# A change to a kernel

A Trainium2 kernel in raw Bass. Each change is traced through the code before it is run; then its result is given, and at the end why.

## The inputs

From the reference program:

~~~python
D_MODEL = 2048
BATCH = 1
SEQ = 256
DEPTH = 2
N_MIXERS = 2
POOL_WINDOWS = (2, 4, 8, 16)
N_POOL_GROUPS = 4
POOL_GROUP_DIM = D_MODEL // N_POOL_GROUPS
ATTN_PATTERNS = ((128, 1), (512, 4), (2048, 16))
N_ATTN_GROUPS = 3
HEAD_DIM = 128
N_SLOTS = 8
GROUP_WIDTH = N_SLOTS * HEAD_DIM
QKV_WIDTH = 3 * N_ATTN_GROUPS * GROUP_WIDTH
BLOCK = 128
N_TOTAL_HEADS = N_ATTN_GROUPS * N_SLOTS
D_FF = 4 * D_MODEL
LN_EPS = 1e-5
DEEPNORM_ALPHA = (2 * DEPTH) ** 0.25
DEEPNORM_BETA = (8 * DEPTH) ** -0.25
N_POOL_LAYERS = (DEPTH + 1) // 2
N_ATTN_LAYERS = DEPTH // 2
DEPTH_2 = 1
MIX_WIDTH = D_MODEL
SSM_WIDTH = MIX_WIDTH // 2
SSM_GROUP = 16
SSM_GROUPS = SSM_WIDTH // SSM_GROUP
SSM_STATE = 64
DT_MIN = 1e-3
DT_MAX = 1e-1
QK_NOPE_DIM = 128
QK_ROPE_DIM = 64
V_HEAD_DIM = 128
MLA_WIDTH = MIX_WIDTH - SSM_WIDTH
MLA_HEADS = MLA_WIDTH // V_HEAD_DIM
Q_LORA_RANK = D_MODEL // 4
KV_LORA_RANK = D_MODEL // 8
ROPE_THETA = 10000.0
Q_BLOCK = 128
CONV_WIDTH = 3
RMS_EPS = 1e-6
def setup_inputs(seed=0):
    out = dict(first_inputs(seed))
    for name, value in second_inputs(seed + 1).items():
        if name != "x":
            out[name + "_2"] = value
    return out
def setup_inputs(seed=0):
    import zlib
    import numpy as np
    out = dict(_drawn_inputs(seed))
    spreads = {}
    factors = {'attn_norm_w_2': 3.322,
     'ssm_lambda_re_2': 200.0,
     'ssm_lambda_im_2': 32.088,
     'ssm_log_dt_2': 35.856,
     'ssm_b_re_2': 44.576,
     'ssm_b_im_2': 45.088,
     'ssm_c_re_2': 44.448,
     'ssm_c_im_2': 44.68,
     'ssm_b_glu_2': 3.357}
    for name, (base, spread) in spreads.items():
        noise = np.random.default_rng([zlib.crc32(name.encode()), seed]).standard_normal(out[name].shape)
        drawn = base * np.exp(spread * noise) if base else spread * noise
        out[name] = __import__('jax').numpy.asarray(drawn.astype(out[name].dtype))
    for name, factor in factors.items():
        out[name] = (out[name] * factor).astype(out[name].dtype)
    return out
~~~

## The kernel

This version passes the check below. Parts that the changes do not touch are left out, as marked.

~~~python
from contextlib import ExitStack
import concourse.bass as bass
from concourse import mybir
F32 = mybir.dt.float32
F32R = mybir.dt.float32r
I32 = mybir.dt.int32
ALU = mybir.AluOpType
ACT = mybir.ActivationFunctionType
AX = mybir.AxisListType
P = 128
T = 256
D = 2048
# ... lines 13 to 16 left out
SLOTS = 4
CW = 2048
# ... lines 19 to 36 left out
STAGES = (("pool_in", 4), ("pool_group", 1), ("pool_out", 4), ("mlp0", 32), ("attn", 24), ("attn_out", 2),
          ("mlp1", 32), ("mixer", 11), ("ffn", 33))
QUAD, N_QUADS = {}, 0
for _name, _n in STAGES:
    QUAD[_name] = N_QUADS
    N_QUADS += _n
BLOCK, _b = {}, 0
for _name, _n in (("pool_in", 4), ("pool_group", 4), ("mlp0", 16), ("mlp1", 16), ("proj", 4), ("ffn", 22)):
    BLOCK[_name] = _b
    _b += _n
UNITS, _u = {}, 4
for _name, _n in (("pool_out", 4), ("mlp0", 64), ("attn_out", 4), ("mlp1", 64), ("ffn", 44)):
    UNITS[_name] = _u
    _u += 2 * _n
TAIL, _t = {}, 0
for _name, _n in (("pool_out", 1), ("mlp0", 4), ("attn_out", 2), ("mlp1", 4), ("out_mla", 2), ("ffn", 4)):
    TAIL[_name] = _t
    _t += _n
HIDDEN = {"mlp0": 0, "mlp1": FF // HID, "ffn": 2 * FF // HID}
WIDE = {"mlp0": 0, "mlp1": FF // P, "ffn": 2 * FF // P}
ROWED = {"mix0": 0, "mix1": 1, "attn2": 2, "ffn2": 3}
ROWED_IN = {"mix0": 0, "mlp0": 0, "mix1": 0, "attn2": 2, "ffn2": 0}
FEATURES = (("pool_scale", DT), ("ln_mix_g", 2 * DT), ("ln_mix_b", 2 * DT), ("ln_mlp_g", 2 * DT), ("ln_mlp_b", 2 * DT),
            ("attn_norm_w_2", DT), ("ffn_norm_w_2", DT), ("ssm_d_2", 8), ("ssm_b_glu_2", 8),
            ("mla_q_norm_w_2", 4), ("mla_kv_norm_w_2", 2), ("ssm_out_norm_w_2", 8), ("mla_out_norm_w_2", 8),
            ("ffn_conv_w_2", 3 * 2 * FF2 // P), ("ffn_conv_b_2", 2 * FF2 // P))
FEAT, N_FEAT = {}, 0
for _name, _n in FEATURES:
    FEAT[_name] = N_FEAT
    N_FEAT += _n
CONSTS = (("ident", P), ("causal", 384), ("slope", 24), ("twin", P),
          ("count", 4 * PAD), ("freq", 1), ("turns", 1), ("quarter", 1), ("right", 1), ("sign", 1), ("ln_eps", 1), ("rms_eps", 1))
# ... lines 69 to 72 left out
LO0, _l = {}, 0
for _name, _n in (("mix0", 8), ("mlp0", 8), ("mix1", 8), ("attn2", 8), ("q", 1), ("kv", 1), ("mla", 8), ("ffn2", 8)):
    LO0[_name] = _l
    _l += _n
TOKEN = {c: i for i, c in enumerate([("mix0", 0), ("mix0", 1), ("mlp0", 0), ("mlp0", 1), ("mix1", 0), ("mix1", 1), ("mlp1", 0), ("attn2", 0),
                                     ("mlp1", 1), ("attn2", 1), ("ffn2", 0), ("ffn2", 1), ("final", 0), ("final", 1)])}
VARIANCE = {c: i for i, c in enumerate(c for c in TOKEN if c[0] != "attn2")}
TURNED = {n: i for i, n in enumerate(("mix0", "mlp0", "mix1", "attn2", "ffn2"))}
GAIN = {"mix0": ("ln_mix_g", 0, "ln_mix_b", 0), "mlp0": ("ln_mlp_g", 0, "ln_mlp_b", 0), "mix1": ("ln_mix_g", DT, "ln_mix_b", DT),
        "attn2": ("attn_norm_w_2", 0, None, 0), "ffn2": ("ffn_norm_w_2", 0, None, 0)}
TURNED_IN = {n: ((0, 1, 2, 3), (4, 5, 6, 7)) for n in TURNED}
TURNED_IN["attn2"] = ((2, 3, 0, 1), (4, 5, 6, 7))
TURNED_IN["ffn2"] = ((0, 1, 4, 5), (2, 3, 6, 7))
ROWS = {n: i for i, n in enumerate(("mix0_g", "mix0_b", "mlp0_g", "mlp0_b", "mix1_g", "mix1_b", "mlp1_g", "mlp1_b", "final_g"))}
# ... lines 87 to 102 left out
PLACE = {c: (QUAD["mixer"] + i // SLOTS, i % SLOTS) for i, c in enumerate(MIXER)}
# ... lines 104 to 112 left out
    def settle(self):
        if self.it is None:
            self.eng.wait_ge(self.sem, self.n)
        else:
            self.eng.wait_ge(self.sem, self.it * self.per + self.n)
# ... lines 118 to 123 left out
def build(nc, x_t, x_rows, gain_rows, weights, ssm_compact, ssm_skip, features, consts, dist_table, ssm_lam, positions, out):
    with ExitStack() as ctx:
# ... lines 126 to 133 left out
        row_mv = sb("row_mv", [P, 2, 2])
        row_std = sb("row_std", [P, 2])
        row_rstd = sb("row_rstd", [P, 2])
# ... lines 137 to 156 left out
        whi = sb("whi", [P, SLOTS, CW], F32R)
        wlo = sb("wlo", [P, SLOTS, CW], F32R)
        resid = sb("resid", [P, 2, D])
# ... lines 160 to 163 left out
        xhi, xlo = x_pair[:, :, 0], x_pair[:, :, 1]
        x_in = at("x_in", 32, [P, DT, T])
        y_x = at("y_x", 48, [P, 4, 4, P])
        staged_at = {"mix0": 68, "mix1": 84, "attn2": 58, "ffn2": 72}
# ... lines 168 to 170 left out
        row_at = {"mix0_g": 40, "mix0_b": 60, "mlp0_g": 78, "mlp0_b": 78, "mix1_g": 40, "mix1_b": 60, "mlp1_g": 68, "mlp1_b": 76,
                  "final_g": 76}
        row = {n: at("row_" + n, k, [P, D]) for n, k in row_at.items()}
# ... lines 174 to 236 left out
        ps = ctx.enter_context(nc.psum_tensor("ps", [P, 8, 512], F32))
# ... lines 238 to 243 left out
        def wait_used(eng, q, s=SLOTS - 1):
            eng.wait_ge(chunk_used, q * SLOTS + (SLOTS + s + 1))
# ... lines 246 to 255 left out
        hi_ready, lo_ready, chunk_used = sem("hi_ready"), sem("lo_ready"), sem("chunk_used")
# ... lines 257 to 262 left out
        tail_done, tok_var, tok_std, tok_xc, tok_turned, tok_y, x_scaled, row_used = (
            sem(n) for n in ("tail_done", "tok_var", "tok_std", "tok_xc", "tok_turned", "tok_y", "x_scaled", "row_used"))
        rows_landed = {n: sem("rows_landed_" + n) for n in ("mix0", "mlp0", "mix1", "mlp1", "final")}
        rows_biased, rows_squared, first_rstd = sem("rows_biased"), sem("rows_squared"), sem("first_rstd")
# ... lines 267 to 270 left out
        rows_made, rows_staged, rows_turned = sem("rows_made"), sem("rows_staged"), sem("rows_turned")
# ... lines 272 to 275 left out
        norm_sq, norm_var, norm_std, norm_y, norm_hi, norm_lo = (
            sem(n) for n in ("norm_sq", "norm_var", "norm_std", "norm_y", "norm_hi", "norm_lo"))
# ... lines 278 to 308 left out
        def row_block(a, tt, nb):
            return a[:, tt, 512 * nb:512 * nb + 512]
# ... lines 311 to 324 left out
        def scan_steps(eng, step, tmp, first, n, j0, j1):
            pairs = slice(first, first + n)
# ... lines 327 to 329 left out
        def scan_levels(eng, step, tmp, first, n):
            pairs = slice(first, first + n)
# ... lines 332 to 335 left out
        def scan_carry(eng, step, tmp, first, n):
            m, pairs = ROUND - 1, slice(first, first + n)
# ... lines 338 to 350 left out
        def scan_shift(eng, step, first, n):
            pairs = slice(first, first + n)
# ... lines 353 to 362 left out
        def copy_y(op, hf, n, rest):
            a, k = n // 4, n % 4
            banks, tiles = (slice(4, 6), slice(0, 4)) if hf == 0 else (slice(6, 7), slice(4, 6)) if rest else (slice(7, 8), slice(6, 8))
# ... lines 366 to 370 left out
        def _(sp):
            def load(q, s, width=CW):
                sp.wait_ge(lo_ready, q * SLOTS + (s + 1))
                sp.dma_start(raw[:, s, 0:width],
                             weights[bass.ds(q * SLOTS + s, 1), :, 0:width].rearrange("a p c -> p (a c)")).then_inc(landed[s], 16)
            xv = x_t.rearrange("(n p) t -> p n t", p=P)
            def load_piece(p, s0, s1, landed_):
                c = slice(512 * p, 512 * p + 512)
# ... lines 379 to 397 left out
            def load_row(name):
                sp.dma_start(row[name][:], gain_rows[ROWS[name]].partition_broadcast(P)).then_inc(rows_landed[name[:-2]], 16)
            for p in range(3):
                sp.wait_ge(piece_lo, 4 * p + 4)
                c = slice(512 * p, 512 * p + 512)
# ... lines 403 to 410 left out
            sp.dma_start(resid[:], x_rows.rearrange("(a p) c -> p a c", p=P)).then_inc(resid_landed, 16)
            load_quads(3, QUAD["mlp0"] + 2)
# ... lines 413 to 416 left out
            load_quads(QUAD["mlp0"] + 2, QUAD["attn"])
# ... lines 418 to 425 left out
            load_quads(QUAD["attn_out"], QUAD["mlp1"] + 2)
# ... lines 427 to 429 left out
            load_row("mlp1_g")
            load_row("mlp1_b")
            load_quads(QUAD["mlp1"] + 2, QUAD["mixer"])
# ... lines 433 to 442 left out
            sp.wait_ge(norm_lo, LO0["attn2"] + 8)
# ... lines 444 to 455 left out
            load_quads(QUAD["ffn"], QUAD["ffn"] + 2)
            sp.wait_ge(norm_lo, LO0["ffn2"] + 8)
            load_row("final_g")
            load_quads(QUAD["ffn"] + 2, N_QUADS)
            ov = out.rearrange("(a p) c -> p a c", p=P)
            for h in range(2):
                c = slice(1024 * h, 1024 * h + 1024)
                sp.wait_ge(tok_y, 2 * h + 2)
                sp.dma_start(ov[:, 0, c], out_rows[:, 0, c]).then_inc(out_landed, 16)
            for nb in (1, 3):
                c = slice(512 * nb, 512 * nb + 512)
# ... lines 467 to 470 left out
        def _(act):
            step = Steps(act, act_steps)
            def hi1(q, s, width=CW):
                act.wait_ge(landed[s], q * 16 + 16)
                act.wait_ge(chunk_used, q * SLOTS + (s + 1))
                act.activation(whi[:, s, 0:width], raw[:, s, 0:width], ACT.Copy).then_inc(hi_ready, 1)
# ... lines 477 to 488 left out
            def norm_root(name):
                k = NORM[name]
                act.wait_ge(norm_lo, LO0[name])
                act.wait_ge(norm_var, k + 1)
                act.activation(std[:], norm_ps(name), ACT.Sqrt, scale=1.0 / (NORMS[k][1] * P), bias=ccol("rms_eps")).then_inc(norm_std, 1)
            def norm_high(name, dst_hi):
# ... lines 495 to 498 left out
                for p in range(PIECES[k]):
                    act.wait_ge(norm_y, t0 + p + 1)
                    act.activation(dst_hi[:, p * w:p * w + w, :], y[:, p * w:p * w + w, :], ACT.Copy).then_inc(norm_hi, 1)
            def row_sqrt(name, tt, eps):
                act.wait_ge(tok_var, VARIANCE[name, tt] + 1)
                act.activation(row_std[:, tt:tt + 1], row_mv[:, tt, 1:2], ACT.Sqrt, bias=ccol(eps)).then_inc(tok_std, 1)
            def x_piece(name, y, tt, p):
                n = 4 * tt + p
                gain, g0, bias, b0 = GAIN[name]
                if LO0[name] + n >= 4:
                    act.wait_ge(norm_lo, LO0[name] + max(0, n - 3))
                act.wait_ge(tok_turned, 8 * TURNED[name] + n + 1)
                for i in range(4):
                    k = 4 * p + i
                    o, turned_x = y[:, p, i, :], ps[:, TURNED_IN[name][tt][p], i * P:i * P + P]
                    if bias is None:
                        ins = act.activation(o, turned_x, ACT.Copy, scale=fcol(gain, g0 + k))
                    else:
                        ins = act.activation(o, turned_x, ACT.Identity, scale=fcol(gain, g0 + k), bias=fcol(bias, b0 + k))
                ins.then_inc(x_scaled, 1)
                act.wait_ge(x_scaled, 8 * TURNED[name] + n + 1)
                act.activation(xhi[:, 4 * p:4 * p + 4, tt * P:tt * P + P], y[:, p], ACT.Copy).then_inc(norm_hi, 1)
            def stage(name, tt):
                act.wait_ge(rows_made, 2 * ROWED[name] + tt + 1)
                act.activation(staged[name][:, tt, :], ps[:, ROWED_IN[name] + tt, :], ACT.Copy).then_inc(rows_staged, 1)
            def tail(name, eps, y, q, widths=(CW,) * 4, none=False):
                if name != "mlp0":
                    row_sqrt(name, 0, eps)
                if none:
                    hi1(*PLACE["none", 0], MIXER_WIDTH["none"])
                hi1(q, 0, widths[0])
                if none:
                    x_piece(name, y, 0, 0)
                    hi1(q, 1, widths[1])
                else:
# ... lines 534 to 555 left out
            def table_out(j, last=False):
# ... lines 557 to 561 left out
                for i in range(STEP):
                    rows = slice(32 * i, 32 * i + 32)
# ... lines 564 to 616 left out
            def x_high(p):
                act.wait_ge(x_landed[p], 16)
                act.activation(xhi[:, 4 * p:4 * p + 4, :], x_in[:, 4 * p:4 * p + 4, :], ACT.Copy).then_inc(x_hi_ready, 1)
            x_high(0)
            for s in range(SLOTS):
                act.wait_ge(piece_landed[min(s, 2)], 16)
                act.activation(whi[:, s, 0:512], raw[:, s, 0:512], ACT.Copy).then_inc(piece_hi, 1)
# ... lines 624 to 626 left out
            for p in range(1, 4):
                x_high(p)
                c = slice(512 * p, 512 * p + 512)
                if p < 3:
                    act.wait_ge(piece_landed[p + 2], 16)
                for s in range(SLOTS):
                    if p == 3:
                        act.wait_ge(landed[s], 16)
                    act.activation(whi[:, s, c], raw[:, s, c], ACT.Copy).then_inc(piece_hi if p < 3 else hi_ready, 1)
# ... lines 636 to 642 left out
            def scale_resid(tt):
                act.wait_ge(resid_landed, 16)
                act.mul(resid[:, tt, :], resid[:, tt, :], ALPHA).then_inc(resid_ready, 1)
# ... lines 646 to 660 left out
            def mixed_high(g):
                grp = 3 - g
                act.wait_ge(block_free, 2 + BLOCK["pool_group"] + g + 1)
                act.activation(xhi[:, 4 * grp:4 * grp + 4, :], u_pad[:, g, :, PAD:PAD + T], ACT.Copy).then_inc(y_hi, 1)
# ... lines 665 to 702 left out
            tail("mix0", "ln_eps", y_x, QUAD["mlp0"])
            mlp("mlp0", True)
            tail("mlp0", "ln_eps", y_x, QUAD["attn"], ATTN_WIDTHS[0])
# ... lines 706 to 738 left out
                for s in range(SLOTS):
                    hi1(q + 3, s, ATTN_WIDTHS[0][s] if h < N_HEADS - 1 else CW)
            for h in range(N_HEADS):
                attn_head(h)
            exps(N_HEADS - 1)
            copy_turned(N_HEADS - 1)
            copy_head(N_HEADS - 1)
            hi4(QUAD["attn_out"] + 1)
# ... lines 747 to 753 stand in the diff
                act.activation(row_std[:, tt:tt + 1], row_square[:, tt:tt + 1], ACT.Sqrt, scale=1.0 / D, bias=ccol("rms_eps")).then_inc(tok_std, 1)
            row_sqrt("mlp1", 0, "ln_eps")
            hi1(QUAD["mixer"], 0)
            hi1(QUAD["mixer"], 1)
            row_squares(0)
            square_root(0)
            act.wait_ge(first_rstd, 1)
            for nb in range(4):
                act.activation(row_block(xn, 0, nb), row_block(resid, 0, nb), ACT.Copy, scale=row_rstd[:, 0:1]).then_inc(tok_xc, 1)
            x_piece("attn2", y_x, 0, 0)
            row_sqrt("mlp1", 1, "ln_eps")
            x_piece("attn2", y_x, 0, 1)
            hi1(QUAD["mixer"], 2)
            x_piece("attn2", y_x, 0, 2)
            row_squares(1)
            square_root(1)
            hi1(QUAD["mixer"], 3)
            x_piece("attn2", y_x, 0, 3)
            for p in range(4):
                x_piece("attn2", y_x, 1, p)
# ... lines 774 to 778 left out
            def copy_u(b):
                if b == 0:
                    act.wait_ge(rows_turned, 2 * ROWED["attn2"] + 2)
# ... lines 782 to 803 left out
            stage("attn2", 0)
            hi_mixer(4, 7)
            stage("attn2", 1)
# ... lines 807 to 874 left out
            def mla_high(h):
# ... lines 876 to 878 left out
                act.activation(mla_hi[:, h, :], mla_out[:, h, :], ACT.Copy, scale=fcol("mla_out_norm_w_2", h)).then_inc(norm_hi, 1)
# ... lines 880 to 924 left out
            tail("ffn2", "rms_eps", y_x, QUAD["ffn"], none=True)
            q0, b0, h0, n = QUAD["ffn"], BLOCK["ffn"], HIDDEN["ffn"], FF2 // HID
            def conv_first(g, half_):
                act.wait_ge(tile_summed, g * 8 + (WIDE["ffn"] + 4 * half_ + 4))
# ... lines 929 to 955 left out
            hi4_first("ffn2", q0 + 1)
# ... lines 957 to 965 left out
            for nb in (0, 2):
                o = row_block(out_rows, 1, nb)
                act.activation(o, o, ACT.Copy, scale=row_rstd[:, 1:2]).then_inc(final_scaled, 1)
# ... lines 969 to 973 left out
        def _(dve):
            step = Steps(dve, dve_steps)
            def lo1(q, s, width=CW):
                dve.wait_ge(hi_ready, q * SLOTS + (s + 1))
                dve.tensor_tensor(wlo[:, s, 0:width], raw[:, s, 0:width], whi[:, s, 0:width].bitcast(F32),
                                  ALU.subtract).then_inc(lo_ready, 1)
# ... lines 980 to 986 left out
            def norm(name, gain, src, dst_hi, dst_lo):
# ... lines 988 to 994 left out
                def lo(p):
                    dve.wait_ge(norm_hi, LO0[name] + p + 1)
                    a = slice(p * w, p * w + w)
                    dve.tensor_tensor(dst_lo[:, a, :], y[:, a, :], dst_hi[:, a, :].bitcast(F32), ALU.subtract).then_inc(norm_lo, 1)
# ... lines 999 to 1025 left out
            def close_stats(tt, rms):
# ... lines 1027 to 1034 left out
                ins.then_inc(tok_var, 1)
            def open_rstd(name, tt):
                dve.wait_ge(tok_std, TOKEN[name, tt] + 1)
                step(dve.reciprocal(row_rstd[:, tt:tt + 1], row_std[:, tt:tt + 1]))
                step.settle()
# ... lines 1040 to 1048 left out
            def x_low(name, y, tt, p):
                dve.wait_ge(norm_hi, LO0[name] + 4 * tt + p + 1)
                o = slice(4 * p, 4 * p + 4), slice(tt * P, tt * P + P)
                dve.tensor_tensor(xlo[:, o[0], o[1]], y[:, p], xhi[:, o[0], o[1]].bitcast(F32), ALU.subtract).then_inc(norm_lo, 1)
            def tail(name, last, sem_, base, y, q, widths=(CW,) * 4, none=False, scale=None):
                rms, n = GAIN[name][2] is None, len(last)
                def add_last(i):
                    nb, banks, place, _ = last[i]
                    wait_used(dve, *place)
# ... lines 1058 to 1114 left out
            def lo4_first(name, out_, q):
                for s in range(SLOTS):
                    lo1(q + 1, s)
                dve.wait_ge(rows_turned, 2 * ROWED[name] + 2)
# ... lines 1119 to 1144 left out
            dve.sem_inc(lo_ready, SLOTS)
# ... lines 1146 to 1169 left out
            def x_low_first(p):
                a = slice(4 * p, 4 * p + 4)
                dve.wait_ge(x_hi_ready, p + 1)
                dve.tensor_tensor(xlo[:, a, :], x_in[:, a, :], xhi[:, a, :].bitcast(F32), ALU.subtract).then_inc(x_lo_ready, 1)
            x_low_first(0)
            for s in range(SLOTS):
                dve.wait_ge(piece_hi, s + 1)
                dve.tensor_tensor(wlo[:, s, 0:512], raw[:, s, 0:512], whi[:, s, 0:512].bitcast(F32), ALU.subtract).then_inc(piece_lo, 1)
            lr, li, dt = lam[:, 0, :], lam[:, 1, :], par[:, 0, :]
            for p in range(1, 4):
                x_low_first(p)
                c = slice(512 * p, 512 * p + 512)
                for s in range(SLOTS):
                    if p < 3:
                        dve.wait_ge(piece_hi, 4 * p + s + 1)
                    else:
                        dve.wait_ge(hi_ready, s + 1)
                    dve.tensor_tensor(wlo[:, s, c], raw[:, s, c], whi[:, s, c].bitcast(F32),
                                      ALU.subtract).then_inc(piece_lo if p < 3 else lo_ready, 1)
                if p == 1:
# ... lines 1190 to 1192 left out
                    dve.sem_inc(angles_ready, 1)
# ... lines 1194 to 1196 left out
            dve.sem_inc(angles_ready, 1)
            reduce_angle(par[:, 3, :], par[:, 4, :], par[:, 5, :], 1.0 / TWO_PI, 0.25, TWO_PI / 4)
            dve.sem_inc(angles_ready, 1)
            lo1(2, 0)
# ... lines 1201 to 1253 left out
            def mixed_low(g):
                grp = 3 - g
                dve.wait_ge(y_hi, g + 1)
                dve.tensor_tensor(xlo[:, 4 * grp:4 * grp + 4, :], u_pad[:, g, :, PAD:PAD + T],
                                  xhi[:, 4 * grp:4 * grp + 4, :].bitcast(F32), ALU.subtract).then_inc(y_lo, 1)
                lo1(QUAD["pool_out"], g)
            g0 = QUAD["pool_group"]
            rope_angles()
            lo1(2, 1)
            pooled_mean(0)
            lo1(2, 2)
            pooled_low(0)
            reduce_angle(rope_wave[:], rope_angle, rope_tmp, ccol("turns"), ccol("quarter"), ccol("right"))
            dve.sem_inc(angles_ready, 1)
            lo1(2, 3)
            lo1(3, 0)
# ... lines 1270 to 1273 left out
            lo1(3, 1)
# ... lines 1275 to 1277 left out
            lo1(3, 2)
            pooled_low(1)
            factor_power(2)
            lo1(3, 3)
            factor_power(1)
            factor_power(0)
            lo1(g0, 0)
            step(dve.tensor_scalar(z_pow[:, 2], z_pow[:, 1], -1.0, None, ALU.mult))
            step.settle()
            dve.sem_inc(table_ready, 1)
            lo1(g0, 1)
            pooled_mean(2)
            lo1(g0, 2)
            pooled_low(2)
            lo1(g0, 3)
# ... lines 1293 to 1309 left out
            tail("mix0", [(3, (6, 7), (q + 3, 3), TAIL["pool_out"] + 1)], down_free, u + 6, y_x, QUAD["mlp0"])
            mlp("mlp0")
            tail("mlp0", mlp_tail("mlp0"), down_free, UNITS["mlp0"] + 120, y_x, QUAD["attn"], ATTN_WIDTHS[0])
# ... lines 1313 to 1338 left out
            def attn_head(h):
                q = h * 3 + QUAD["attn"]
                lo1(q + 1, 0)
                if h:
                    shift(h - 1)
                lo1(q + 1, 1)
                if h:
                    probs(h - 1)
                lo1(q + 1, 2)
                lo1(q + 1, 3)
                for n in range(4):
                    sum_qk(h, n)
                    lo1(q + 2, n, ATTN_WIDTHS[2][n])
                if h:
                    head_low(h - 1)
                for n in range(4, 6):
                    sum_qk(h, n)
                    lo1(q + 3, n - 4, ATTN_WIDTHS[0][n - 4] if h < N_HEADS - 1 else CW)
                for s in range(2, SLOTS):
                    lo1(q + 3, s, ATTN_WIDTHS[0][s] if h < N_HEADS - 1 else CW)
            attn_head(0)
            dve.wait_ge(dist_landed, 16)
            dve.wait_ge(rows_landed["mlp0"], 16)
            rescale_gain("mlp0", "mlp0_g", row_used)
            for h in range(1, N_HEADS - 1):
                attn_head(h)
            dve.wait_ge(rows_landed["mlp0"], 32)
# ... lines 1366 to 1369 left out
            head_low(N_HEADS - 1)
            q, u = QUAD["attn_out"], UNITS["attn_out"]
            lo1(q + 1, 0)
            lo1(q + 1, 1)
            for nb in range(2):
                wait_used(dve, q, nb + 2)
                add_block(nb, 2 * nb, down_free, 2, u + 2 * nb + 2)
                lo1(q + 1, nb + 2)
# ... lines 1378 to 1391 stand in the diff
            dve.wait_ge(rows_landed["mlp1"], 32)
            for i, (nb, banks, _, done) in enumerate(last):
# ... lines 1394 to 1401 stand in the diff
                if i == 1:
# ... lines 1403 to 1421 stand in the diff
            def steps_of(hf, j0, j1):
                scan_steps(dve, step, scan_tmp, 16 * hf, SCAN_DVE, j0, j1)
            def close_scan(hf):
                for s0 in range(0, SCAN_DVE, 6):
                    scan_carry(dve, step, scan_tmp, 16 * hf + s0, 6)
                scan_shift(dve, step, 16 * hf, SCAN_DVE)
                dve.sem_inc(scan_done, 1)
            def wave_k():
# ... lines 1430 to 1468 left out
            def gate_y(i):
                a = slice(2 * i, 2 * i + 2)
                dve.wait_ge(glu_sig, i + 1)
                dve.sem_inc(fill_free, 1)
# ... lines 1473 to 1483 left out
            def add_ssm(nb):
                wait_used(dve, *PLACE["out_ssm", 2 * nb + 1])
                for tt in range(2):
                    r = row_block(resid, tt, nb)
# ... lines 1488 to 1490 left out
            def mla_low(h):
                dve.wait_ge(norm_hi, LO0["mla"] + h + 1)
                dve.scalar_tensor_tensor(out=mla_lo[:, h, :], in0=mla_out[:, h, :], scalar=fcol("mla_out_norm_w_2", h),
                                         in1=mla_hi[:, h, :].bitcast(F32), op0=ALU.mult, op1=ALU.subtract).then_inc(norm_lo, 1)
# ... lines 1495 to 1562 left out
            for nb in range(2):
# ... lines 1564 to 1566 left out
                for tt in range(2):
                    r = row_block(resid, tt, nb)
# ... lines 1569 to 1576 left out
            tail("ffn2", last, fill_free, FILL["out_mla", 2], y_x, QUAD["ffn"], none=True, scale=mla_rstd)
            q0, h0, n = QUAD["ffn"], HIDDEN["ffn"], FF2 // HID
# ... lines 1579 to 1593 left out
            def group(g, q, q_up, adds, last=False):
# ... lines 1595 to 1597 left out
                lo1(q, 0)
# ... lines 1599 to 1602 left out
                for s in range(1, SLOTS):
                    sum_tile(value_sum, q_up, s, s)
                    lo1(q, s)
# ... lines 1606 to 1614 left out
                for s in range(SLOTS):
# ... lines 1616 to 1619 left out
                    lo1(q + 1, s)
# ... lines 1621 to 1632 left out
            def finish_first():
                open_rstd("final", 0)
                for nb in range(4):
                    dve.scalar_tensor_tensor(out=row_block(out_rows, 0, nb), in0=row_block(resid, 0, nb), scalar=row_rstd[:, 0:1],
                                             in1=row["final_g"][:, 512 * nb:512 * nb + 512], op0=ALU.mult, op1=ALU.mult).then_inc(tok_y, 1)
# ... lines 1638 to 1640 left out
            q, base = q0 + 3 * n - 1, UNITS["ffn"] + 8 * (n - 1)
            for nb in range(4):
                dve.wait_ge(tail_done, TAIL["ffn"] + nb + 1)
# ... lines 1644 to 1657 left out
            dve.reciprocal(row_rstd[:, 1:2], row_std[:, 1:2]).then_inc(final_rstd, 1)
            dve.wait_ge(final_rstd, 1)
            for nb in (1, 3):
                o = row_block(out_rows, 1, nb)
                dve.tensor_scalar(o, o, row_rstd[:, 1:2], None, ALU.mult).then_inc(tok_y, 1)
        @block.gpsimd
        def _(pool):
# ... lines 1665 to 1690 left out
            pool.sem_inc(inner_stored, 16)
            pool.sem_inc(tables_stored, 48)
            pool.sem_inc(job_copied, 1)
            pool.sem_inc(lags_copied, 1)
            pool.wait_ge(table_ready, 1)
            step.settle()
            with pool.Fori(0, JOBS) as j:
# ... lines 1698 to 1700 left out
                for e in range(2):
                    tile = bass.ds(j * 2 + e, 1)
                    def product(first, table, n, both, wide):
# ... lines 1704 to 1711 left out
                        for g in range(2):
                            rows = slice(64 * g, 64 * g + 64)
# ... lines 1714 to 1721 left out
                pool.sem_inc(job_ready, 1)
# ... lines 1723 to 1747 left out
            pool.sem_inc(powers_ready, 1)
            rest = 16 - SCAN_DVE
            for hf in range(2):
# ... lines 1751 to 1757 left out
                pool.sem_inc(scan_rest_done, 1)
            for i in range(4):
                a = slice(2 * i, 2 * i + 2)
# ... lines 1761 to 1779 left out
        def _(pe):
            pe.sem_inc(chunk_used, SLOTS)
            pe.sem_inc(block_free, 2)
            pe.sem_inc(down_free, 4)
            pe.sem_inc(head_lo, 1)
            def chunk(q, s):
                pe.wait_ge(lo_ready, q * SLOTS + (SLOTS + s + 1))
# ... lines 1787 to 1790 left out
            def tile(o, s, off, stride, kts, xh, xl, x_ready=None):
                for k in range(kts):
                    if x_ready is not None and k % 4 == 0:
                        pe.wait_ge(x_ready[0], x_ready[1] + k // 4 + 1)
                    c = slice(off + k * stride, off + k * stride + P)
                    ins = three(o, whi[:, s, c], wlo[:, s, c], xh[:, k, :], xl[:, k, :], k == 0, k == kts - 1)
                return ins
            def wide_high(q, s, o, ks):
                for k in ks:
                    c = slice(k * P, k * P + P)
                    ins = pe.matmul(o, whi[:, s, c], x_pair[:, k].rearrange("p h t -> p (h t)"), start=k == 0, stop=False)
                return ins
            def wide_low(q, s, o, ks):
                for k in ks:
                    c = slice(k * P, k * P + P)
                    ins = pe.matmul(o[:, 0:T], wlo[:, s, c], xhi[:, k, :], start=False, stop=k == DT - 1)
                return ins
            def wide_tile(q, s, bank, n_used):
                pe.wait_ge(hi_ready, q * SLOTS + (s + 1))
                wide_high(q, s, ps[:, bank, :], range(DT))
                chunk(q, s)
                wide_low(q, s, ps[:, bank, :], range(DT)).then_inc(chunk_used, n_used)
# ... lines 1813 to 1819 left out
            def rows_first(name, q, width, between):
                for tt in range(2):
                    o, t = ps[:, ROWED_IN[name] + tt, 0:width], slice(tt * P, tt * P + P)
                    for p in range(4):
                        n = LO0[name] + 4 * tt + p + 1
                        pe.wait_ge(norm_hi, n)
                        pe.wait_ge(hi_ready, q * SLOTS + (p + 1))
                        for j in range(4):
                            pe.matmul(o, xhi[:, 4 * p + j, t], whi[:, p, j * width:j * width + width], start=p + j == 0, stop=False)
                        if tt:
                            for j in range(4):
                                pe.matmul(o, xhi[:, 4 * p + j, t], wlo[:, p, j * width:j * width + width], start=False, stop=False)
                        pe.wait_ge(norm_lo, n)
                        for j in range(4):
                            ins = pe.matmul(o, xlo[:, 4 * p + j, t], whi[:, p, j * width:j * width + width], start=False,
                                            stop=tt == 1 and p + j == 6)
                        if tt:
                            ins.then_inc(chunk_used, 1)
                        elif p == 2:
                            between()
                    if tt == 0:
                        for p in range(4):
                            chunk(q, p)
                            for j in range(4):
                                ins = pe.matmul(o, xhi[:, 4 * p + j, t], wlo[:, p, j * width:j * width + width], start=False, stop=p + j == 6)
                        if name in ROWED:
                            ins.then_inc(rows_made, 1)
# ... lines 1847 to 1852 stand in the diff
                    for i in range(4):
                        ins = pe.transpose(block_ps(set_)[:, i, tt * P:tt * P + P], staged[name][:, tt, i * P:i * P + P], ccol("ident"))
                    ins.then_inc(rows_turned, 1)
            def wide_second(name, q, w):
                pe.wait_ge(rows_staged, 2 * ROWED[name] + 1)
                wide_tile(q, 0, 0, 1)
                turn_rows(name, 1)
                wide_tile(q, 1, 1, 1)
# ... lines 1861 to 1863 left out
            def quad_tile(q, set_, s, slot, n_used, x_ready=None, order=range(DT), free=False):
                chunk(q, slot)
                o = block_ps(set_)[:, s, :]
                for n, k in enumerate(order):
                    if x_ready is not None and n % 4 == 0:
                        pe.wait_ge(x_ready[0], x_ready[1] + n // 4 + 1)
                    c = slice(k * P, k * P + P)
                    ins = three(o, whi[:, s, c], wlo[:, s, c], xhi[:, k, :], xlo[:, k, :], n == 0, n == DT - 1)
                    if free and n in (3, 7):
                        ins.then_inc(x_tail_free, 1)
                ins.then_inc(chunk_used, n_used)
# ... lines 1875 to 1888 left out
            def rows_tile(o, s, tt, kts, xh, xl, first, last, j0=0):
                t = slice(tt * P, tt * P + P)
                for j, k in enumerate(kts, j0):
                    c = slice(j * 512, j * 512 + 512)
                    pe.matmul(o, xh[:, k, t], whi[:, s, c], start=first and j == 0, stop=False)
                    pe.matmul(o, xh[:, k, t], wlo[:, s, c], start=False, stop=False)
                    ins = pe.matmul(o, xl[:, k, t], whi[:, s, c], start=False, stop=last and j == 3)
                return ins
            def turn_x(name, src, tt):
                for nb in range(4):
                    pe.wait_ge(tok_xc, 8 * TURNED[name] + 4 * tt + nb + 1)
                    for i in range(4):
                        c = slice(512 * nb + i * P, 512 * nb + i * P + P)
                        ins = pe.transpose(ps[:, TURNED_IN[name][tt][nb], i * P:i * P + P], src[:, tt, c], ccol("ident"))
                    ins.then_inc(tok_turned, 1)
            def down(q, u, hidden, between=None):
                pe.wait_ge(hidden_lo, hidden)
                for s in range(SLOTS):
                    if s == 2 and between is not None:
                        between()
                    chunk(q, s)
# ... lines 1910 to 1912 left out
                    ins.then_inc(chunk_used, 1)
            def down_last(q, u, hidden, hi, lo, tables=False, between=None):
                pe.wait_ge(hidden_lo, hidden)
                for tt in range(2):
                    if tt and tables:
                        ssm_tables(JOBS - 1)
                    for s in range(SLOTS):
                        if tt == 0:
                            chunk(q, s)
# ... lines 1922 to 1925 left out
                        rows_tile(ps[:, 4 + s, :], s, tt, range(4), hi, lo, True, True).then_inc(chunk_used if tt else tail_done, 1)
                        if tt and s == 1 and between is not None:
                            between()
# ... lines 1929 to 1941 left out
            def mlp(name, other, tables=False):
# ... lines 1943 to 1949 left out
                def turn_other():
                    pe.wait_ge(down_free, other)
                    turn_x(first, resid, 1)
                def turn_next():
                    pe.wait_ge(job_copied, JOBS + 1)
                    pe.wait_ge(lags_copied, JOBS + 1)
                    turn_x("mlp0", resid, 0)
                pe.wait_ge(block_free, b0 + 2)
                rows_first(first, q0, 512, turn_other)
# ... lines 1959 to 1969 left out
            for p in range(4):
                for s in range(SLOTS):
# ... lines 1972 to 1976 left out
                    else:
                        pe.wait_ge(hi_ready, s + 1)
                    for k in ks:
                        pe.matmul(o, whi[:, s, k * P:k * P + P], xhi[:, k, :], start=k == 0, stop=False)
                    if s == 0:
                        pe.wait_ge(x_lo_ready, p + 1)
                    for k in ks:
                        pe.matmul(o, whi[:, s, k * P:k * P + P], xlo[:, k, :], start=False, stop=False)
                    if p < 3:
                        pe.wait_ge(piece_lo, 4 * p + s + 1)
                    else:
                        chunk(0, s)
                    for k in ks:
                        ins = pe.matmul(o, wlo[:, s, k * P:k * P + P], xhi[:, k, :], start=False, stop=k == DT - 1)
                    if p == 3:
                        ins.then_inc(chunk_used, 1)
            for b in range(1, 4):
                quad_block(b, b % 2, b + 1)
            for g in range(4):
# ... lines 1996 to 1998 left out
                chunk(QUAD["pool_group"], g)
                for nt in range(4):
                    ins = tile(block_ps(b % 2)[:, nt, :], g, nt * P, 512, 4, pool_hi[g % 3], pool_lo[g % 3])
                ins.then_inc(chunk_used, 1)
            q, u = QUAD["pool_out"], UNITS["pool_out"]
            def pool_rows(n, tt, s):
                return rows_tile(down_ps(n)[:, tt, :], s, tt, range(12 - 4 * s, 16 - 4 * s), xhi, xlo, s == 0, s == 3)
            for nb in range(3):
                pe.wait_ge(down_free, u + 2 * nb - 2)
                for s in range(SLOTS):
                    chunk(q + nb, s)
# ... lines 2010 to 2012 left out
                    pool_rows(nb, 1, s).then_inc(chunk_used, 1)
            pe.wait_ge(down_free, u + 4)
            for s in range(SLOTS):
                chunk(q + 3, s)
                ins = pool_rows(3, 0, s)
            ins.then_inc(tail_done, 1)
            pe.wait_ge(block_free, 2 + BLOCK["mlp0"])
            pe.wait_ge(table_landed, 32)
            for s in range(SLOTS):
                pool_rows(3, 1, s).then_inc(chunk_used, 1)
                if s == 1:
                    turn_x("mix0", resid, 0)
            mlp("mlp0", u + 8, True)
            def turn_attn():
                pe.wait_ge(down_free, UNITS["mlp0"] + 128)
                turn_x("mlp0", resid, 1)
            def v_part(h, j):
# ... lines 2030 to 2032 left out
                chunk(q, j)
                for tt in range(2):
                    o, t = ps[:, tt, 0:V_ROW], slice(tt * P, tt * P + P)
                    for k in range(4 * j, 4 * j + 4):
                        c = slice((k - 4 * j) * V_ROW, (k - 4 * j + 1) * V_ROW)
                        pe.matmul(o, xhi[:, k, t], whi[:, j, c], start=k == 0, stop=False)
                        pe.matmul(o, xhi[:, k, t], wlo[:, j, c], start=False, stop=False)
                        ins = pe.matmul(o, xlo[:, k, t], whi[:, j, c], start=False, stop=k == DT - 1)
                ins.then_inc(chunk_used, 1)
# ... lines 2042 to 2070 left out
            def attn_head(h):
# ... lines 2072 to 2076 left out
                else:
                    rows_first("mlp0", QUAD["attn"], V_ROW, turn_attn)
# ... lines 2079 to 2092 left out
            low, high = range(4), range(4, 8)
            chunk(q, 0)
            pe.wait_ge(qk_summed, 6 * N_HEADS - 2)
            head_rows(0, 0, 0, low)
            scores(N_HEADS - 1)
            head_rows(0, 1, 0, low).then_inc(chunk_used, 1)
            chunk(q, 1)
            head_rows(1, 0, 1, low)
            head_rows(1, 1, 1, low).then_inc(chunk_used, 1)
            chunk(q, 2)
            head_rows(0, 0, 2, high[0:2])
            turn(N_HEADS - 1)
            head_rows(0, 1, 2, high[0:2])
            pe.wait_ge(head_lo, N_HEADS)
            for tt in range(2):
                head_rows(0, tt, 2, high[2:3], 2)
            mix(N_HEADS - 1, 1)
            pe.wait_ge(head_lo, 1 + N_HEADS)
            head_rows(0, 0, 2, high[3:4], 3)
            head_rows(0, 1, 2, high[3:4], 3).then_inc(chunk_used, 1)
            chunk(q, 3)
            head_rows(1, 0, 3, high)
            head_rows(1, 1, 3, high).then_inc(chunk_used, 1)
            for tt in range(2):
                for s in range(SLOTS):
                    if tt == 0:
                        chunk(q + 1, s)
                    ins = head_rows(2 + s // 2, tt, s, high if s % 2 else low)
                    if tt:
                        ins.then_inc(chunk_used, 1)
                        if s == 1:
                            turn_x("mix1", resid, 0)
                    elif s % 2:
                        ins.then_inc(tail_done, 1)
            mlp("mlp1", u + 8)
            turn_x("attn2", xn, 0)
            def turn_mixer():
                pe.wait_ge(down_free, UNITS["mlp1"] + 128)
                turn_x("attn2", xn, 1)
# ... lines 2132 to 2156 left out
            def twin_k():
                pe.wait_ge(k_wave_ready, 1)
                pe.matmul(half(3, 0), ccol("twin"), k_waved[:], start=True, stop=True).then_inc(rope_done, 1)
            def proj_tile(i):
                if i % 4 == 0:
                    pe.wait_ge(block_free, n0 + i // 4 + 1)
                q, s = PLACE["proj", i]
                if i == 14:
# ... lines 2165 to 2171 stand in the diff
            for i in range(5, 7):
                proj_tile(i)
            drive(0)
            drive(1)
            for i in range(7, 10):
                proj_tile(i)
            drive(2)
            drive(3)
# ... lines 2180 to 2188 left out
            def project_q(h):
                q, s = PLACE["mla", h]
                chunk(q, s)
# ... lines 2192 to 2197 left out
            def project_kv(h):
                s = PLACE["mla", h][1]
                tile(half(1, 0), s, 1024, 256, 2, ckv_hi, ckv_lo)
                for tt in range(2):
                    o = ps[:, 1, T + tt * HD:T + (tt + 1) * HD]
                    for k in range(2):
                        c, t = slice(1024 + k * 256 + P, 1024 + k * 256 + 256), slice(tt * P, tt * P + P)
                        pe.matmul(o, ckv_hi[:, k, t], whi[:, s, c], start=k == 0, stop=False)
                        pe.matmul(o, ckv_hi[:, k, t], wlo[:, s, c], start=False, stop=False)
                        ins = pe.matmul(o, ckv_lo[:, k, t], whi[:, s, c], start=False, stop=k == 1)
                ins.then_inc(chunk_used, 1)
            def mla_scores(h):
# ... lines 2210 to 2213 left out
                for qt in range(2):
                    o = ps[:, 2, 128 * qt:128 + 256 * qt]
                    t, keys = slice(qt * P, qt * P + P), slice(0, P + P * qt)
# ... lines 2217 to 2230 left out
            def fill_glu(i, j):
                n = FILL["glu", i]
                q, s = PLACE["glu", i]
                if j == 0:
# ... lines 2235 to 2239 left out
                    chunk(q, s)
                ins = tile(half(6 + n % 2, j), s, j * P, 256, 8, gelu_hi, gelu_lo, (gelu_lo_ready, 0) if i + j == 0 else None)
                if j:
                    ins.then_inc(chunk_used, 1)
# ... lines 2244 to 2247 left out
            def out_ready(kind, i):
                n = FILL[kind, i // 2]
                chunk(*PLACE[kind, i])
# ... lines 2251 to 2258 left out
                elif i < 2:
                    pe.wait_ge(norm_lo, LO0["mla"] + 4 * i + 4)
            def out_fill(kind, i, tt):
# ... lines 2262 to 2264 left out
                if tt:
                    ins.then_inc(chunk_used, 1)
# ... lines 2267 to 2282 left out
            pe.wait_ge(norm_lo, LO0["q"] + 1)
            project_q(0)
            pe.wait_ge(norm_lo, LO0["kv"] + 1)
# ... lines 2286 to 2320 left out
            for tt in range(2):
                for i in range(4, 8):
# ... lines 2323 to 2325 left out
                    if tt:
                        ins.then_inc(chunk_used, 2 if i == 7 else 1)
                        if i == 5:
                            turn_x("ffn2", xn, 0)
                    elif i % 2:
                        ins.then_inc(tail_done, 1)
            def turn_ffn():
                pe.wait_ge(fill_free, FILL["out_mla", 2] + 4)
                turn_x("ffn2", xn, 1)
            q0, b0, h0, n = QUAD["ffn"], BLOCK["ffn"], HIDDEN["ffn"], FF2 // HID
            w0 = WIDE["ffn"]
# ... lines 2337 to 2340 left out
            rows_first("ffn2", q0, 512, turn_ffn)
            wide_second("ffn2", q0 + 1, w0)
            with pe.Fori(0, n - 1) as g:
                up(g + 1, g * 3 + (q0 + 2))
                down(g * 3 + (q0 + 4), g * 8 + UNITS["ffn"], g + (h0 + 1))
            down_last(q0 + 3 * n - 1, UNITS["ffn"] + 8 * (n - 1), h0 + n, end_hi, end_lo)
# ... lines 2347 to 2376 left out
def pack_weights(i):
# ... lines 2378 to 2389 left out
    def ffn(up, down):
# ... lines 2391 to 2463 left out
~~~

## The check

Each version is built for the chip and then run in the instruction-level simulator with its race detector on. The run must end, and the outputs must be finite and agree with the reference within bounds. A version can fail by a data race, a semaphore race, a deadlock, NaN or inf, wrong values, a read of memory that it has not written, or a refusal by the build. The simulator fills memory that was never written with NaN and refuses most reads of bytes that still belong to an earlier tile.

## Change 1, to the kernel above

~~~diff
--- before.py
+++ after.py
@@ -747,7 +747,7 @@
             tail("mix1", "ln_eps", y_x, QUAD["mlp1"])
             mlp("mlp1")
             def row_squares(tt):
-                act.wait_ge(rows_biased, tt + 1)
+                act.wait_ge(rows_biased, 4 * tt + 4)
                 act.activation(xn[:, tt, :], resid[:, tt, :], ACT.Square, accum_out=row_square[:, tt:tt + 1]).then_inc(rows_squared, 1)
             def square_root(tt):
                 act.wait_ge(rows_squared, tt + 1)
@@ -1378,14 +1378,13 @@
             tail("mix1", [(2, (4, 5), (q + 1, 1), TAIL["attn_out"] + 1), (3, (6, 7), (q + 1, 3), TAIL["attn_out"] + 2)], down_free, u + 4,
                  y_x, QUAD["mlp1"])
             mlp("mlp1")
-            def gain_rows_of(tt):
-                dve.wait_ge(tok_var, VARIANCE["mlp1", tt] + 1)
-                step(dve.scalar_tensor_tensor(out=resid[:, tt, :], in0=resid[:, tt, :], scalar=row_mv[:, tt, 0:1], in1=row["mlp1_g"][:],
+            def gain_block(tt, nb):
+                r = row_block(resid, tt, nb)
+                step(dve.scalar_tensor_tensor(out=r, in0=r, scalar=row_mv[:, tt, 0:1], in1=row["mlp1_g"][:, 512 * nb:512 * nb + 512],
                                               op0=ALU.subtract, op1=ALU.mult))
-                step.settle()
-            def bias_rows_of(tt):
-                open_rstd("mlp1", tt)
-                dve.scalar_tensor_tensor(out=resid[:, tt, :], in0=resid[:, tt, :], scalar=row_rstd[:, tt:tt + 1], in1=row["mlp1_b"][:],
+            def bias_block(tt, nb):
+                r = row_block(resid, tt, nb)
+                dve.scalar_tensor_tensor(out=r, in0=r, scalar=row_rstd[:, tt:tt + 1], in1=row["mlp1_b"][:, 512 * nb:512 * nb + 512],
                                          op0=ALU.mult, op1=ALU.add).then_inc(rows_biased, 1)
             q, base = QUAD["mixer"], UNITS["mlp1"] + 120
             last = mlp_tail("mlp1")
@@ -1394,8 +1393,12 @@
                 dve.wait_ge(tail_done, done)
                 add_half(0, nb, banks[0], down_free, base + i + 1)
             close_stats(0, False)
-            gain_rows_of(0)
-            bias_rows_of(0)
+            dve.wait_ge(tok_var, VARIANCE["mlp1", 0] + 1)
+            for nb in range(4):
+                gain_block(0, nb)
+            open_rstd("mlp1", 0)
+            for nb in range(4):
+                bias_block(0, nb)
             for i, (nb, banks, place, _) in enumerate(last):
                 wait_used(dve, *place)
                 add_half(1, nb, banks[1], down_free, base + 4 + i + 1)
@@ -1403,19 +1406,30 @@
                     dve.wait_ge(tok_std, TOKEN["attn2", 0] + 1)
                     dve.reciprocal(row_rstd[:, 0:1], row_std[:, 0:1]).then_inc(first_rstd, 1)
             close_stats(1, False)
-            gain_rows_of(1)
+            dve.wait_ge(tok_var, VARIANCE["mlp1", 1] + 1)
+            gain_block(1, 0)
+            gain_block(1, 1)
             x_low("attn2", y_x, 0, 0)
-            bias_rows_of(1)
+            gain_block(1, 2)
+            gain_block(1, 3)
+            open_rstd("mlp1", 1)
+            bias_block(1, 0)
+            bias_block(1, 1)
             x_low("attn2", y_x, 0, 1)
+            bias_block(1, 2)
+            bias_block(1, 3)
             lo1(q, 0)
             x_low("attn2", y_x, 0, 2)
-            dve.wait_ge(rows_biased, 2)
+            dve.wait_ge(rows_biased, 8)
             normalise("attn2", 1)
             x_low("attn2", y_x, 0, 3)
-            for s in range(1, SLOTS):
-                lo1(q, s)
-            for p in range(4):
-                x_low("attn2", y_x, 1, p)
+            lo1(q, 1)
+            x_low("attn2", y_x, 1, 0)
+            lo1(q, 2)
+            x_low("attn2", y_x, 1, 1)
+            lo1(q, 3)
+            x_low("attn2", y_x, 1, 2)
+            x_low("attn2", y_x, 1, 3)
             def lo_mixer(i0, i1):
                 for c in MIXER[i0:i1]:
                     lo1(*PLACE[c], MIXER_WIDTH[c[0]] if c[0] in MIXER_WIDTH else CW)
@@ -1847,6 +1861,36 @@
                 if name in ROWED:
                     pe.wait_ge(chunk_used, q * SLOTS + 2 * SLOTS)
                     pe.sem_inc(rows_made, 1)
+            def rows_mixed(name, q, width, between):
+                def place(tt):
+                    return ps[:, ROWED_IN[name] + tt, 0:width], slice(tt * P, tt * P + P)
+                def high(tt, p):
+                    o, t = place(tt)
+                    n = LO0[name] + 4 * tt + p + 1
+                    pe.wait_ge(norm_hi, n)
+                    pe.wait_ge(hi_ready, q * SLOTS + (p + 1))
+                    for j in range(4):
+                        pe.matmul(o, xhi[:, 4 * p + j, t], whi[:, p, j * width:j * width + width], start=p + j == 0, stop=False)
+                    pe.wait_ge(norm_lo, n)
+                    for j in range(4):
+                        pe.matmul(o, xlo[:, 4 * p + j, t], whi[:, p, j * width:j * width + width], start=False, stop=False)
+                def low(tt, p):
+                    o, t = place(tt)
+                    chunk(q, p)
+                    for j in range(4):
+                        ins = pe.matmul(o, xhi[:, 4 * p + j, t], wlo[:, p, j * width:j * width + width], start=False, stop=p + j == 6)
+                    return ins
+                for p in range(4):
+                    high(0, p)
+                    if p == 2:
+                        between()
+                for p in range(4):
+                    ins = low(0, p)
+                    if p == 3:
+                        ins.then_inc(rows_made, 1)
+                    high(1, p)
+                for p in range(4):
+                    low(1, p).then_inc(chunk_used, 1)
             def turn_rows(name, set_):
                 for tt in range(2):
                     pe.wait_ge(rows_staged, 2 * ROWED[name] + tt + 1)
@@ -2165,7 +2209,7 @@
                     quad_tile(q, i // 4 % 2, i % 4, s, 1, order=LAST_ORDER, free=True)
                 else:
                     quad_tile(q, i // 4 % 2, i % 4, s, 1)
-            rows_first("attn2", QUAD["mixer"], 512, turn_mixer)
+            rows_mixed("attn2", QUAD["mixer"], 512, turn_mixer)
             pe.wait_ge(rows_staged, 2 * ROWED["attn2"] + 1)
             proj_tile(4)
             turn_rows("attn2", 0)
~~~

### Trace

1. Hunks in order.
 - ACT `row_squares`: the wait on `rows_biased` goes from `tt + 1` to `4 * tt + 4`. It guards `resid[:, tt, :]`, and `xn[:, tt, :]` is written.
 - DVE `gain_rows_of`/`bias_rows_of` become `gain_block`/`bias_block`, on 512-column pieces of `resid`, `mlp1_g` and `mlp1_b`. `rows_biased` now gets one increment per block.
 - DVE call sites for `tt = 0`: a `tok_var` wait, four gain blocks, `open_rstd`, four bias blocks.
 - DVE call sites for `tt = 1`: the blocks are interleaved with `x_low` and `lo1`, the wait becomes `rows_biased` 8, and `lo1(q, 1..3)` alternates with `x_low("attn2", y_x, 1, p)`.
 - PE: new `rows_mixed`, using banks 2 and 3 and semaphores `norm_hi`, `norm_lo`, `hi_ready`, `lo_ready` (through `chunk`), `chunk_used` and `rows_made`.
 - PE: `rows_first("attn2", ...)` becomes `rows_mixed("attn2", ...)`.

2. `rows_biased` counts. Row 0 gives four increments, so `row_squares(0)` waits for 4. Row 1 gives four more, so `row_squares(1)` waits for 8, as does DVE before `normalise("attn2", 1)`. Old totals were 1 and 2. The counts agree.

3. Is a bias block able to read `resid` before its gain block has landed? The Trainium skill's VectorE page warns that same-engine read-after-write needs a semaphore. The removed `step.settle()` stood right after the gain. Between gain and bias, `open_rstd` now runs `step(dve.reciprocal(...))` and then `step.settle()`, which waits for the `Steps` count, the four gain blocks included. That settle covers both rows, because `open_rstd("mlp1", 1)` stands after `gain_block(1, 3)` and before `bias_block(1, 0)`. Operands are `[128, 512]` SBUF slices with a `[P, 1]` scalar, the former form at smaller width.

4. Could the gain read `row_mv` early, or the loaded rows? `dve.wait_ge(tok_var, VARIANCE["mlp1", tt] + 1)` precedes the gain for each row, and `dve.wait_ge(rows_landed["mlp1"], 32)` precedes the whole passage. Both old waits survive the rewrite.

5. Is there a cycle between ACT and DVE around `x_low("attn2", y_x, 0, 0)`? It waits for `norm_hi` 25 (`LO0["attn2"]` is 24). On ACT, `x_piece("attn2", y_x, 0, 0)` comes after `square_root(0)` and `first_rstd`, and before `row_sqrt("mlp1", 1, ...)`. DVE gives `first_rstd` in its `i == 1` branch, earlier. Next, `open_rstd("mlp1", 1)` waits for `tok_std` 9; ACT makes 7 (mlp1, 0), 8 (attn2, 0), 9 (mlp1, 1), then `x_piece(0, 1)`. `x_low(0, 1)` wants 26, produced after that. DVE then does two bias blocks, reaching 8, and `lo1(q, 0)`. ACT's `hi1(QUAD["mixer"], 2)` and `x_piece(0, 2)` precede `row_squares(1)`. `x_low(0, 2)` follows. No wait points backwards.

6. The tail of DVE: `lo1(q, 1)`, `x_low(1, 0)`, `lo1(q, 2)`, `x_low(1, 1)`, `lo1(q, 3)`, `x_low(1, 2)`, `x_low(1, 3)`. `hi1(mixer, 1..3)` all precede `x_piece(0, 3)` on ACT, so the `hi_ready` waits are met. `x_piece(1, p)` with n = 4 to 7 waits for `norm_lo` 25 to 28. All of those come from row 0's `x_low` calls, which precede.

7. PE `rows_mixed`, first loop. `high(0, 0)` waits for `norm_hi` 25, `hi_ready` of slot 0, then `norm_lo` 25. At p = 2 it needs `norm_lo` 27, from `x_low(0, 2)`, and then `between()` runs `turn_x("attn2", xn, 1)`. DVE's `normalise` for row 1 follows `x_low(0, 2)` and does not wait on PE in the printed lines (its body is left out). `high(0, 3)` needs 28, after `normalise`. This order agrees with DVE's.

8. Second loop: `low(0, 0)`, `high(1, 0)`, `low(0, 1)`, `high(1, 1)`, and so on. `low(0, p)` needs `lo_ready` of slot p; `high(1, p)` needs `norm_lo` 29 + p. DVE's tail delivers in just this order; `lo1(q, 3)` comes before `x_low(1, 2)`, which only runs ahead. Fine.

9. Banks. `ROWED_IN["attn2"]` is 2, so row 0 goes to bank 2 and row 1 to bank 3. `TURNED_IN["attn2"]` puts row 0's turned pieces 0 and 1 in banks 2 and 3. `high(0, 0)` follows `norm_hi` 25, so ACT has read bank 2; `high(1, 0)` follows 29, so bank 3 has been read. The two open accumulation groups lie in different banks, and the PSUM page ties `first_mm` clearing to one bank, so neither clears the other. Each has `start` only at p + j == 0, in `high`, first in that bank. The products summed are high×high, low×high and high×low for both rows: complete.

10. `chunk_used`: `low(1, p).then_inc(chunk_used, 1)` gives four, as before, after the last use of each slot. No slot is freed early.

11. `rows_made`: does `rows_mixed` give as many increments as `rows_first` did? In `rows_first`, row 0 gives one by `ins.then_inc(rows_made, 1)`, and the function ends with `pe.wait_ge(chunk_used, q * SLOTS + 2 * SLOTS)` and `pe.sem_inc(rows_made, 1)` for row 1: two per `ROWED` name. In `rows_mixed` the only one is `if p == 3: ins.then_inc(rows_made, 1)` in the second loop. The last loop, `for p in range(4): low(1, p).then_inc(chunk_used, 1)`, increments `chunk_used` alone, and the function ends there. One per call.

12. Who wants the second? ACT's `stage` waits for `2 * ROWED[name] + tt + 1`. `ROWED["attn2"]` is 2, so `stage("attn2", 0)` waits for 5 and `stage("attn2", 1)` for 6. Supply: mix0 gives 2, mix1 gives 2 (mlp0 is not in `ROWED`), and attn2 gives 1. The count stops at 5.

13. Could the missing one come later, from PE itself? After `rows_mixed`, PE waits for `rows_staged` 5 (met by `stage("attn2", 0)`), runs `proj_tile(4)`, then `turn_rows("attn2", 0)`. That function is printed whole: for tt = 1 it waits for `rows_staged` 2·2 + 1 + 1 = 6, and it gives no `rows_made`. `rows_staged` 6 comes only from `stage("attn2", 1)`, which sits on `rows_made` 6. The next producer of `rows_made` is `rows_first("ffn2", ...)`, far behind on PE's own queue. Each queue waits for the other: ACT at `stage("attn2", 1)`, PE at `turn_rows`. `copy_u(0)`, which waits for `rows_turned` 6, lies behind as well.

14. Could an earlier fault come first? Steps 2 to 10 found none in the printed lines. The bodies of `normalise` and `chunk` are left out; their callers' waits agree. No new operand shape breaks a rule, so a build refusal is not indicated.

15. Weighing: the lost `rows_made` increment for row 1 holds on every schedule, since no printed instruction can supply it before PE blocks. The forecast is a hang of ACT, PE and then the rest, shortly after the attn2 row projection.

Verdict before the run: it deadlocks (chance of passing: 3 in 100).

### Result

The version deadlocked.

~~~text
DeadlockException: Deadlock detected!
simulate(): machine quiescent with 56 timeline(s) still parked — deadlock:
  core 0 I-12070: parked on SemWait { wait: SyncWait { sync_type: semaphore, id: 151, ant_name: Some("rows_staged"), wait_mode: sem_ge_imm, wait_value: Some(6), wait_reg: None }, receive_overhead_ns: 29 }
  core 0 I-12
~~~

## Trying a fix

Trace steps 11 to 13 found it: `I-12070` parks on `rows_staged` 6, the second wait in `turn_rows("attn2", 0)`, because `stage("attn2", 1)` lacks `rows_made` 6. The message is cut there. `rows_mixed` must signal row 1 after its last matmul completes.

~~~diff
--- before.py
+++ after.py
@@ -1892,4 +1892,7 @@
                 for p in range(4):
                     low(1, p).then_inc(chunk_used, 1)
+                if name in ROWED:
+                    pe.wait_ge(chunk_used, q * SLOTS + 2 * SLOTS)
+                    pe.sem_inc(rows_made, 1)
             def turn_rows(name, set_):
                 for tt in range(2):
~~~

The four initial `chunk_used` increments plus one per slot through `q` reach `q * SLOTS + 2 * SLOTS`, so the wait is met only once row 1 is complete. Then `rows_made` becomes 6 and ffn2 later gets its expected 7 and 8. This is the ending of `rows_first`. The remaining risk is a race in left-out lines, hidden by the hang; the printed waits make that unlikely. Chance of passing: 91 in 100.

The patched version passed the check.

The run confirms that one more `rows_made` for row 1 ends the hang, and the check's race detector found no race in the block-wise passage; the patched version was not run on a chip. The patch cures the fault and keeps the whole change. PE waits at the end of `rows_mixed` for its own last matmuls before `proj_tile(4)`, as it did with `rows_first`.

## Why change 1 failed

A wait whose value is computed from a fixed number of increments per call can be met only if the increments given in all reach that value, by the routine itself or by other code that is not held behind the wait. The rule comes from the code: `stage` counts two `rows_made` per `ROWED` name. Before the change the end of `rows_first`, a wait on `chunk_used` and a `sem_inc`, supplied row 1's share. A chip would hang too, by the same count (not run).

The trace in hindsight. The forecast was right, by the right cause. Steps 11 to 13 decided it. Two side remarks are inexact, neither of them deciding. Step 8 says that DVE's tail delivers in just PE's order, but each of `lo1(q, 1)` to `lo1(q, 3)` comes one place earlier than PE needs it, not `lo1(q, 3)` alone; this is harmless, since `lo1` waits only for `hi_ready`. Step 14 counts the body of `chunk` as left out, but its wait `pe.wait_ge(lo_ready, q * SLOTS + (SLOTS + s + 1))` is printed. Step 3 rests on the body of `Steps`, of which only `settle` is printed, and step 7 on the left-out `normalise`. The patched version keeps the block-wise gain and bias and the `rows_mixed` order unchanged, so the simulator's pass supports what steps 2 to 10 conclude, that nothing else there fails the check; it settles nothing for the chip.

To carry over. When a new routine replaces one that signals a counting semaphore, count its increments per call, including any trailing `sem_inc` outside the loops, against every wait whose value is computed from a fixed number per call.
